# A change to a kernel

A Trainium2 kernel in raw Bass. Each change is traced through the code before it is run; then its result is given, and at the end why.

## The inputs

From the reference program:

~~~python
D_MODEL = 1024
BATCH = 1
SEQ = 512
DEPTH = 1
CTX_LEN = 256
GRID_W = 64
CHUNK = 64
EPS = 1e-6
GLA_HEADS = 4
GLA_DK = 64
GLA_DV = 128
GLA_INNER = GLA_HEADS * GLA_DV
GLA_RANK = 16
GLA_GATE_NORM = 16.0
SSD_HEADS = 8
SSD_P = 64
SSD_N = 64
SSD_GROUPS = 2
SSD_INNER = SSD_HEADS * SSD_P
SSD_CONV_DIM = SSD_INNER + 2 * SSD_GROUPS * SSD_N
CONV_K = 3
D_MIX = GLA_INNER + SSD_INNER
D_FF = -(-8 * D_MODEL // (3 * 256)) * 256
PROJ_SIZES = (GLA_HEADS * GLA_DK, GLA_HEADS * GLA_DK, GLA_INNER, GLA_INNER, 2 * GLA_RANK,
              SSD_INNER, SSD_CONV_DIM, 2 * SSD_HEADS)
D_IN_PROJ = sum(PROJ_SIZES)
PROJ_SPLITS = tuple(int(s) for s in np.cumsum(PROJ_SIZES)[:-1])
DEPTH_2 = 2
N_BRANCH = 4
BRANCH_WIDTH = 256
HEAD_DIM = 64
N_HEADS = BRANCH_WIDTH // HEAD_DIM
MLA_Q_RANK = 256
MLA_KV_RANK = 128
MLA_NOPE_DIM = 64
MLA_ROPE_DIM = 32
MLA_V_DIM = BRANCH_WIDTH // N_HEADS
ROPE_BASE = 10000.0
CONV_CH = BRANCH_WIDTH
CONV_WIDTH = 31
FORGET_BIAS_INIT = 3.0
TOP_K = 2
def setup_inputs(seed=0):
    out = dict(first_inputs(seed))
    for name, value in second_inputs(seed + 1).items():
        if name != "x":
            out[name + "_2"] = value
    return out
def setup_inputs(seed=0):
    import zlib
    import numpy as np
    out = dict(_drawn_inputs(seed))
    spreads = {}
    factors = {'conv_b': 4.02,
     'gla_bg_f': 2.769,
     'gla_bg_b': 2.969,
     'b_gate_2': 8.0,
     'b_forget_2': 56.232,
     'mla_q_norm_2': 8.0,
     'mla_kv_norm_2': 8.0,
     'conv_b_2': 6.546,
     'conv_ln_g_2': 7.291,
     'conv_ln_b_2': 8.0,
     'b_router_group_2': 4.623,
     'b_router_expert_2': 6.121}
    for name, (base, spread) in spreads.items():
        noise = np.random.default_rng([zlib.crc32(name.encode()), seed]).standard_normal(out[name].shape)
        drawn = base * np.exp(spread * noise) if base else spread * noise
        out[name] = jnp.asarray(drawn.astype(out[name].dtype))
    for name, factor in factors.items():
        out[name] = (out[name] * factor).astype(out[name].dtype)
    return out
~~~

## The kernel

This version passes the check below. Parts that the changes do not touch are left out, as marked.

~~~python
# ... lines 1 to 4 stand in the diff
F32R = mybir.dt.float32r
I32 = mybir.dt.int32
U32 = mybir.dt.uint32
ALU = mybir.AluOpType
ACT = mybir.ActivationFunctionType
AX = mybir.AxisListType
P = 128
D = 1024
KD = D // P
LAT, CTX = 512, 256
LT, CT = LAT // P, CTX // P
NT = LT + CT
HB = 512
EPS_A = 1e-6
GH, GK, GV = 4, 64, 128
GR = 16
GATE_NORM = 16.0
SH, SP_, SN = 8, 64, 64
SG = 2
FF = 2816
FT = FF // P
ROWS, GW = LAT // 64, 64
CONV_T = 6
# ... lines 28 to 36 left out
NE, EF = 32, 256
GROUPS, PER_GROUP = 4, 8
CAP = 80
OVER = (2 * LAT - 1) // CAP
# ... lines 41 to 46 stand in the diff
    with ExitStack() as ctx:
        def sb(name, shape, dt=F32):
            return ctx.enter_context(nc.sbuf_tensor(name, shape, dt))
        ring_sems, block_sems, layer_sems = {}, {}, {}
        inside = {"now": False}
        RING = {"chunk_free", "all_done", "set_back", "clearing", "out_done",
                "tab_zero", "tab_put", "tab_in", "ov_in", "y_fill", "xg_in0", "xg_in1", "comb_in"} | {f"chunk_in{n}" for n in range(SLOTS)}
        def S(name):
            table = ring_sems if name in RING else layer_sems if inside["now"] else block_sems
            if name not in table:
                spare = [s for n, s in block_sems.items() if n not in taken] if table is layer_sems else []
                if spare:
                    n = next(n for n in block_sems if n not in taken)
                    taken.add(n)
                    table[name] = block_sems[n]
                else:
                    table[name] = ctx.enter_context(nc.semaphore(name if table is not layer_sems else "layer_" + name))
            return table[name]
# ... lines 65 to 71 left out
        ps = ctx.enter_context(nc.psum_tensor("banks", [P, 8, HB], F32))
# ... lines 73 to 78 left out
        with ExitStack() as place:
            hT, ring, arena = large("", F32, place)
        hT_r, ring_r, arena_r = large("_parts", F32R, ctx)
        ident = sb("ident", [P, P])
# ... lines 83 to 86 left out
        ones = sb("ones", [P, P])
# ... lines 88 to 111 left out
        def rendezvous(eng, name):
            passed[name] = passed.get(name, 0) + 1
            eng.drain().then_inc(S("stage_done"), 1)
            eng.wait_ge(S("stage_done"), 4 * passed[name])
        def mm(out, pairs):
            pairs = list(pairs)
            for i, (l, r) in enumerate(pairs):
                last = nc.tensor.matmul(out, l, r, start=(i == 0), stop=(i == len(pairs) - 1))
            return last
# ... lines 121 to 147 left out
        def split_hi(act, n, q, it, s):
# ... lines 149 to 151 left out
            nc.scalar.activation(hi_unit(s[1]), unit_of(ring, n, q), ACT.Copy).then_inc(S("unit_hi"), 1)
        def split_lo(dve, n, q, s):
            dve.wait_ge(S("unit_hi"), s[0] + 1)
            nc.vector.tensor_tensor(unit_of(ring_r, n, q), unit_of(ring, n, q), hi_unit(s[1]).bitcast(F32), ALU.subtract).then_inc(S("unit_lo"), 1)
        def parts_hi(act, name, hi, src):
            for h, x in zip(hi, src):
                nc.scalar.activation(h, x, ACT.Copy).then_inc(S(name + "_hi"), 1)
        def parts_lo(dve, name, hi, src, lo, at=0):
            for i, (h, x, l) in enumerate(zip(hi, src, lo)):
                dve.wait_ge(S(name + "_hi"), at + i + 1)
                nc.vector.tensor_tensor(l, x, h.bitcast(F32), ALU.subtract).then_inc(S(name + "_lo"), 1)
        def load(sp, n, it, halves):
            sp.wait_ge(S("chunk_free"), n + 1 + SLOTS * it)
            for dst, src in halves:
                sp.dma_start(dst, src).then_inc(S(f"chunk_in{n % SLOTS}"), 16)
        def landed(pe, n, it):
            pe.wait_ge(S(f"chunk_in{n % SLOTS}"), 32 * (n // SLOTS + 1) + 32 * it)
# ... lines 169 to 173 left out
        def A(at, *shape):
            return cut(at, *shape)[0]
# ... lines 176 to 187 left out
        qk = A(2048, NT, 512)
        v_gla = A(5120, NT, 512)
        r_silu = A(8192, LT, 512)
        z_silu = A(10240, LT, 512)
        g_log = A(12288, NT, 512)
# ... lines 193 to 195 left out
        d_skip = A(15568, SH)
        img = A(15616, CONV_T, ROWS + 2, GW + 2)
        line = A(15616 + 3960, CONV_T, CTX + 2)
# ... lines 199 to 201 left out
        dt_b = A(23684, 16)
        sp_t1 = A(23700, 512)
        sp_t2 = A(24212, 512)
# ... lines 205 to 211 stand in the diff
        g_ek = A(22272, 256)
        g_q = A(22528, 256)
        g_k = A(22784, 256)
        g_kT = A(23040, 2, P)
        g_qz = A(23296, GH, P)
        g_att = A(23808, GH, P)
# ... lines 218 to 234 stand in the diff
        y_out = A(8192, LT, D)
        hid = A(2048, FT, LAT)
        ffn_sil = A(13312, 2, HB)
        f_out = A(18432, LT, D)
        xf_hat = A(14336, LT, D)
        up_x_hi = [A_r(18432 + LAT * k, LAT) for k in range(KD)]
        hT_lat = [hT[:, k, 0:LAT] for k in range(KD)]
        hT_lo = [hT_r[:, k, 0:LAT] for k in range(KD)]
# ... lines 243 to 267 left out
        def mod_act(act):
# ... lines 269 to 281 left out
            act.wait_ge(S("mod_free"), SLOTS + 12)
            act.dma_start(mod_tmp[0:96, :], mod_row[0:2, :].rearrange("r (k p) -> r k p", p=P)).then_inc(S("mod_turned"), 16)
        def mod_pe(pe):
            pe.sem_inc(S("chunk_free"), SLOTS)
            pe.wait_ge(S("cond_in"), 32)
            nc.tensor.transpose(ps[:, 5, 0:16], mod_tmp[0:16, :], ident[0:16, 0:16]).then_inc(S("cond_acc"), 1)
            pe.wait_ge(S("cond_silu"), 1)
            pe.sem_inc(S("mod_acc"), 1)
            for it, u in rounds(pe, 12, SLOTS):
                landed(pe, N_MOD + u, it)
                pe.wait_ge(S("mod_free"), it * SLOTS + u + 1)
                mm(ps[0:2, u, :], [(c_silu[:, k, :], slot(N_MOD + u)[:, k, :]) for k in range(KD)]).then_inc(S("mod_acc"), 1)
                pe.drain().then_inc(S("chunk_free"), 1)
# ... lines 295 to 298 left out
            nc.tensor.transpose(ps[:, 4, 96:192], mod_tmp[0:96, :], ident[0:96, 0:96]).then_inc(S("cols_acc"), 1)
# ... lines 300 to 304 left out
        def mod_dve(dve):
            V = nc.vector
            dve.wait_ge(S("small_in"), 7 * 16)
            dve.sem_inc(S("mod_free"), SLOTS)
            for it, u in rounds(dve, 12, SLOTS):
                dve.wait_ge(S("mod_acc"), it * SLOTS + u + 2)
                at = bass.ds(it * (SLOTS * HB) + u * HB, HB)
                V.tensor_tensor(mod_row[0:2, at], ps[0:2, u, :], mod_bias[0:2, at], ALU.add).then_inc(S("mod_free"), 1)
# ... lines 313 to 321 left out
            for r, chunk, g in ((0, 1, 0), (1, 1, 0), (0, 4, 8)):
                at = 48 * r + 8 * chunk
# ... lines 324 to 327 left out
        def rms_act(act, name, rows, junk):
# ... lines 329 to 332 left out
            nc.scalar.activation(stat[:, 8:8 + n], stat[:, 0:n], ACT.Sqrt, bias=eps_a[:, :], scale=1.0 / D).then_inc(S(name + "_rms"), 1)
# ... lines 334 to 361 left out
        def modulated(chunk):
            def write(k, t0, w, src):
                r = 48 if t0 >= LT else 0
                return nc.scalar.activation(hT[:, k, t0 * P:t0 * P + w], src, ACT.Identity,
                                            scale=cols[:, r + 8 * (chunk + 1) + k:r + 8 * (chunk + 1) + k + 1],
# ... lines 367 to 374 left out
        tok_of = lambda i: slice(i * P, (i + 1) * P)
# ... lines 376 to 384 left out
        def proj_pe(pe):
# ... lines 386 to 390 left out
            for c, i, c0, w in row_jobs:
                if c != chunk:
                    if chunk >= 0:
                        pe.drain().then_inc(S("chunk_free"), 1)
                    landed(pe, N_IN + c, 0)
                    chunk = c
                mm(ps[:, bank(), 0:w], [(hT[:, k, tok_of(i)], slot(N_IN + c)[:, k, c0:c0 + w]) for k in range(KD)]).then_inc(S("proj_acc"), 1)
                g += 1
            for c, k0, w in col_jobs:
                if c != chunk:
                    pe.drain().then_inc(S("chunk_free"), 1)
                    landed(pe, N_IN + c, 0)
                    chunk = c
                for s0, sw in strips:
                    mm(ps[:, bank(), 0:sw], [(slot(N_IN + c)[:, k, k0 * P:(k0 + 1) * P], hT[:, k, s0:s0 + sw]) for k in range(KD)]).then_inc(S("proj_acc"), 1)
                    g += 1
            for d in range(2):
                for s0, sw in strips:
                    mm(ps[0:GR, bank(), 0:sw], [(slot(N_IN + 5)[:, k, 272 + GR * d:272 + GR * (d + 1)], hT[:, k, s0:s0 + sw]) for k in range(KD)]).then_inc(S("proj_acc"), 1)
                    g += 1
            pe.wait_ge(S("gate_in"), 8 * 16)
            for i in range(NT):
# ... lines 413 to 419 stand in the diff
                    pe.wait_ge(S("logit_free"), i - 1)
                for d in range(2):
                    last = mm(ps[:, 4 + i % 2, 256 * d:256 * (d + 1)],
                              [(lr_t[0:GR, d, tok_of(i)], gate_w[0:GR, d, :]), (ones[0:1, :], gate_b[0:1, 256 * d:256 * (d + 1)])])
                last.then_inc(S("logit_acc"), 1)
        def proj_act(act):
            for d, n in enumerate(("f", "b")):
                act.dma_start(gate_w[0:GR, d, :], t["gla_wg_" + n][0]).then_inc(S("gate_in"), 16)
                act.dma_start(gate_b[0:1, 256 * d:256 * (d + 1)], t["gla_bg_" + n]).then_inc(S("gate_in"), 16)
                act.dma_start(dt_b[0:1, SH * d:SH * (d + 1)], t["dt_bias_" + n]).then_inc(S("gate_in"), 16)
                act.dma_start(a_neg[:, SH * d:SH * (d + 1)], t["a_log_" + n].broadcast_to([P, SH])).then_inc(S("gate_in"), 16)
            act.dma_start(d_skip, t["d_skip"].broadcast_to([P, SH])).then_inc(S("skip_in"), 16)
# ... lines 432 to 434 left out
            for c, i, c0, w in row_jobs:
                act.wait_ge(S("proj_acc"), g + 1)
                nc.scalar.activation(dsts[c][:, i, c0:c0 + w], ps[:, g % 4, 0:w], ACT.Silu if c in (2, 3) else ACT.Copy).then_inc(S("proj_free"), 1)
                g += 1
            for k in range(CONV_T):
                act.wait_ge(S("proj_acc"), g + 1)
                nc.scalar.activation(img[:, k, 1:ROWS + 1, 1:GW + 1], ps[:, g % 4, :].rearrange("p (a b) -> p a b", b=GW), ACT.Copy).then_inc(S("proj_free"), 1)
                g += 1
                act.wait_ge(S("proj_acc"), g + 1)
                nc.scalar.activation(line[:, k, 1:CTX + 1], ps[:, g % 4, 0:CTX], ACT.Copy).then_inc(S("proj_free"), 1)
                g += 1
            act.drain().then_inc(S("img_full"), 1)
            for d in range(2):
                for s0, sw in strips:
                    act.wait_ge(S("proj_acc"), g + 1)
                    nc.scalar.activation(lr_t[0:GR, d, s0:s0 + sw], ps[0:GR, g % 4, 0:sw], ACT.Copy).then_inc(S("proj_free"), 1)
                    g += 1
            for i in range(NT):
                act.wait_ge(S("proj_acc"), g + 1)
                nc.scalar.activation(dt_sp[:, i, :], ps[:, g % 4, 0:16], ACT.Copy).then_inc(S("proj_free"), 1)
# ... lines 455 to 478 left out
        def proj_dve(dve):
            V = nc.vector
            for i in range(NT):
                dve.wait_ge(S("logit_log"), i + 1)
                V.scalar_tensor_tensor(g_log[:, i, :], ps[:, 4 + i % 2, :], 0.0, sp_t2, ALU.min, ALU.subtract).then_inc(S("logit_free"), 1)
            dve.drain()
            flat = dt_sp.rearrange("p a b -> p (a b)")
# ... lines 486 to 505 left out
            for k in range(CONV_T):
                lat = xbc[:, k, 0:LAT].rearrange("p (a b) -> p a b", b=GW)
                ctxl = xbc[:, k, LAT:LAT + CTX]
                for n, (dy, dx) in enumerate(pairs):
                    wcol = convw_c[:, 6 * (3 * dy + dx) + k:6 * (3 * dy + dx) + k + 1]
                    src = img[:, k, dy:dy + ROWS, dx:dx + GW]
                    if n == 0:
                        V.tensor_scalar(lat, src, wcol, None, ALU.mult)
                    else:
                        V.scalar_tensor_tensor(lat, src, wcol, lat, ALU.mult, ALU.add)
# ... lines 516 to 521 left out
                    else:
                        V.scalar_tensor_tensor(ctxl, src, wcol, ctxl, ALU.mult, ALU.add)
                    done = dve.drain()
# ... lines 525 to 614 stand in the diff
                    pe.wait_ge(S("xb_free"), i - 1)
                b = 2 * (i % 2)
                for k in range(4):
                    nc.tensor.transpose(ps[:, b, k * P:(k + 1) * P], xbc[:, k, tok_of(i)], ident[:, :])
                nc.tensor.transpose(ps[:, b + 1, 0:P], xbc[:, 4, tok_of(i)], ident[:, :]).then_inc(S("xb_acc"), 1)
            pe.wait_ge(S("cz_full"), 1)
            for i in range(LT):
                if i >= 2:
                    pe.wait_ge(S("sc_free"), i - 1)
                for g in range(SG):
                    last = mm(ps[:, 4 + i % 2, g * P:(g + 1) * P], [(xbc[:, 4, tok_of(i)], s_cz[:, g, tok_of(i)])])
                last.then_inc(S("sc_acc"), 1)
        def ssd_prep_act(act):
            A_ = nc.scalar.activation
            for i in range(NT):
                act.wait_ge(S("xb_acc"), i + 1)
                b = 2 * (i % 2)
                A_(xb_tok[:, i, 0:512], ps[:, b, :], ACT.Copy)
                A_(xb_tok[:, i, 512:640], ps[:, b + 1, 0:P], ACT.Copy).then_inc(S("xb_free"), 1)
            for i in range(LT):
                act.wait_ge(S("sc_acc"), i + 1)
                A_(s_sc[:, i, :, :], ps[:, 4 + i % 2, 0:256].rearrange("p (a b) -> p a b", a=SG), ACT.Copy).then_inc(S("sc_free"), 1)
        def ssd_prep_dve(dve):
            V = nc.vector
            V.memset(s_cz, 0.0)
            dve.drain()
# ... lines 641 to 725 stand in the diff
                for g in range(SG):
                    r = slice(64 * g, 64 * (g + 1))
                    st = s_st[r, :].rearrange("p (h k) -> p h k", h=4)
                    V.tensor_tensor(st, st, s_sm[r, 32 + 4 * g:36 + 4 * g][:, :, None].to_broadcast([64, 4, 64]), ALU.mult)
# ... lines 730 to 737 stand in the diff
            v3 = lambda a, k: a.rearrange("p t (h k) -> p t h k", k=k)
            f3 = lambda a, k: a.rearrange("p (h k) -> p h k", k=k)
            V.tensor_tensor(sq, y_gla.rearrange("p t k -> p (t k)"), y_gla.rearrange("p t k -> p (t k)"), ALU.mult)
            dve.drain()
            V.tensor_reduce(stat[:, 0:16], f3(sq, GV), AX.X, ALU.add)
            dve.drain()
            dve.wait_ge(S("skip_in"), 16)
            for i in range(LT):
                V.tensor_tensor(f3(sq[:, 512 * i:512 * (i + 1)], 64), f3(xb_tok[:, i, 0:512], 64), heads(d_skip, SH, 64), ALU.mult)
            dve.drain()
            V.tensor_tensor(y_ssd, y_ssd, sq.rearrange("p (t k) -> p t k", t=LT), ALU.add)
            dve.drain()
            V.tensor_tensor(y_ssd, y_ssd, z_silu, ALU.mult)
# ... lines 751 to 770 left out
        def merge_act(act):
# ... lines 772 to 774 left out
            nc.scalar.activation(stat[:, 24:40], stat[:, 0:16], ACT.Sqrt, bias=eps_a[:, :], scale=1.0 / GV)
            nc.scalar.activation(stat[:, 40:48], stat[:, 16:24], ACT.Sqrt, bias=eps_a[:, :], scale=1.0 / 256).then_inc(S("merge_rms"), 1)
            turn_act(act, "o_turn", LT, plain)
        def plain(k, t0, w, src):
            return nc.scalar.activation(hT[:, k, t0 * P:t0 * P + w], src, ACT.Copy)
        def out_sp(sp):
# ... lines 781 to 786 stand in the diff
                landed(pe, N_OUT + j, 0)
                for i in range(LT):
                    last = mm(ps[:, 2 * i + j, :], [(hT[:, k, tok_of(i)], slot(N_OUT + j)[:, k, :]) for k in range(KD)])
# ... lines 790 to 793 left out
                pe.drain().then_inc(S("chunk_free"), 1)
        def out_act(act):
            for j in range(2):
                for i in range(LT):
                    act.wait_ge(S("mix_acc"), 4 * j + i + 1)
                    nc.scalar.activation(y_out[:, i, j * HB:(j + 1) * HB], ps[:, 2 * i + j, :], ACT.Copy)
# ... lines 800 to 813 left out
        def up_sp(sp):
            for it, u in rounds(sp, UP, SLOTS):
                n = N_GU + u if not isinstance(it, int) else N_GU + it * SLOTS + u
                r = it if not isinstance(it, int) else 0
                at = bass.ds(it * (SLOTS * 256) + u * 256, 256)
# ... lines 819 to 822 left out
        def up_pe(pe):
            pe.wait_ge(S("ffn_turn_free"), KD)
            pe.sem_inc(S("unit_used"), 2)
            pe.wait_ge(S("up_x_lo"), KD)
            for it, u in rounds(pe, UP, SLOTS):
                n, r = up_chunk(it, u)
                for q in range(4):
                    pe.wait_ge(S("unit_lo"), it * (4 * SLOTS) + 4 * u + q + 1)
                    for f in range(2):
                        b = 4 * (u % 2) + 2 * f
                        if q == 0:
                            pe.wait_ge(S("ffn_free"), it * (2 * SLOTS) + 2 * u + f + 1)
# ... lines 835 to 843 left out
                pe.drain().then_inc(S("chunk_free"), 1)
# ... lines 845 to 884 left out
        def down_pe(pe):
            for k in range(FT):
# ... lines 887 to 893 left out
                if f == 1:
                    pe.drain().then_inc(S("chunk_free"), 1)
# ... lines 896 to 1031 left out
        def rope_act(act):
            for at in range(0, OVER * CAP, LAT):
                n = min(LAT, OVER * CAP - at)
                act.dma_start(y_rows[NE * CAP + at:NE * CAP + at + n, :], t["x"][0][0:n, :]).then_inc(S("y_fill"), 16)
# ... lines 1036 to 1041 left out
        def rope_pe(pe):
            pe.wait_ge(S("pos_float"), 1)
            nc.tensor.transpose(ps[:, 0, 0:LT], pos_f[:, :], ident[0:LT, 0:LT]).then_inc(S("pos_acc"), 1)
# ... lines 1045 to 1085 left out
        def mla_pe(pe, R):
            pe.wait_ge(S("rows_in"), 7 * 16)
            nc.tensor.transpose(ps[:, 7, 0:103], rows_tmp[0:103, :], ident[0:103, 0:103]).then_inc(S("c2_acc"), 1)
            pe.sem_inc(S("x_ready"), LT)
            turn_pe(pe, "x_turn", x_res, LT, "x_ready")
            pe.wait_ge(S("x_turn_free"), KD)
            landed(pe, N_Z0, R)
            for i in range(LT):
                mm(ps[:, 2 + i, 0:420], [(hT[:, k, tok_of(i)], slot(N_Z0)[:, k, 0:420]) for k in range(KD)]).then_inc(S("z0_acc"), 1)
            pe.drain().then_inc(S("chunk_free"), 1)
# ... lines 1096 to 1098 left out
            for i in range(LT):
                mm(ps[:, 2 + i, 0:384], [(cq_t[:, k, tok_of(i)], slot(N_UQ)[:, k, 0:384]) for k in range(2)]).then_inc(S("uq_acc"), 1)
            for i in range(LT):
                pe.wait_ge(S("uq_free"), i + 1)
                mm(ps[:, 2 + i, :], [(ckv_t[:, tok_of(i)], slot(N_UQ)[:, 2, :])]).then_inc(S("uq_acc"), 1)
            pe.drain().then_inc(S("chunk_free"), 1)
# ... lines 1105 to 1113 left out
        def mla_act(act):
# ... lines 1115 to 1125 left out
            A_(stat[:, 12:16], stat[:, 4:8], ACT.Sqrt, bias=eps_b[:, :], scale=1.0 / 128).then_inc(S("z0_rms"), 1)
# ... lines 1127 to 1138 left out
            for i in range(LT):
                act.wait_ge(S("uq_acc"), i + 1)
                A_(q_raw[:, i, :, :], ps[:, 2 + i, 0:384].rearrange("p (h d) -> p h d", h=H2), ACT.Copy).then_inc(S("uq_free"), 1)
# ... lines 1142 to 1148 left out
            for g in range(2 * H2):
                act.wait_ge(S("mqk_acc"), g + 1)
                A_((mq_t, mk_t)[g % 2][0:MD, g // 2, :], ps[0:MD, 6 + g % 2, :], ACT.Copy).then_inc(S("mqk_free"), 1)
        def mla_dve(dve):
# ... lines 1153 to 1158 left out
            V.tensor_tensor(f_log[:, :, :], z0[:, :, 416:420], f_bias[:, None, :].to_broadcast([P, LT, H2]), ALU.add).then_inc(S("f_biased"), 1)
# ... lines 1160 to 1206 left out
        def soft_pe(pe, nm, q, k, v, p, pt, row=None):
            def scores(u):
# ... lines 1209 to 1216 left out
                nc.tensor.matmul(ps[:, u % 2, w - P:w], ident[:, :], causal[:, :], start=False, stop=True).then_inc(S(nm + "_acc"), 1)
# ... lines 1218 to 1237 left out
        def soft_act(act, nm, p, pt, scale, branch):
            def turned(u):
# ... lines 1240 to 1243 left out
                nc.scalar.activation(pt[h % 2][:, 0:i + 1, tok_of(i)], ps[:, 2 + u % 2, 0:(i + 1) * P].rearrange("p (a b) -> p a b", b=P),
                                     ACT.Copy).then_inc(S(nm + "_ptc"), 1)
# ... lines 1246 to 1259 left out
        def soft_dve(dve, nm, p, scale):
            V = nc.vector
            for u in range(UNITS):
# ... lines 1263 to 1267 left out
                V.tensor_scalar(stat[:, c:c + 1], stat[:, 4 + c:5 + c], -scale, None, ALU.mult).then_inc(S(nm + "_max"), 1)
# ... lines 1269 to 1273 left out
        def pj_pe(pe, R):
            pe.sem_inc(S("unit_used"), 2)
            for c, (n, tiles) in enumerate(pj_jobs):
# ... lines 1277 to 1294 left out
                pe.drain().then_inc(S("chunk_free"), 1)
# ... lines 1296 to 1504 left out
        def gate_pe(pe, R):
            pe.wait_ge(S("wbr_in"), 4 * 16)
            for j in range(8):
                br, half = divmod(j, 2)
                n = N_GT + j
                for q in range(4):
# ... lines 1511 to 1513 left out
                    for d in range(4):
# ... lines 1515 to 1519 left out
                        if q == 3:
                            c0 = half * HB + d * P
                            mm(ps[:, 4 + d, :], [(w_br[:, br, k, c0:c0 + P], yT[:, br, k, :]) for k in range(2)]).then_inc(S("gt_acc"), 1)
# ... lines 1523 to 1525 left out
                pe.drain().then_inc(S("chunk_free"), 1)
            pe.wait_ge(S("gt_free"), 32)
            for j in range(2):
# ... lines 1529 to 1541 left out
                pe.drain().then_inc(S("chunk_free"), 1)
# ... lines 1543 to 1631 left out
        def route_act(act, lay):
# ... lines 1633 to 1641 left out
            A_(gex, gex, ACT.Exp).then_inc(S("lg_exp"), 1)
            act.wait_ge(S("e_diff"), 1)
            A_(e_w[:, 1, :], e_w[:, 1, :], ACT.Exp).then_inc(S("e_exp"), 1)
        def route_pe(pe):
            pe.sem_inc(S("m_ready"), LT)
            turn_pe(pe, "m_turn", x_res, LT, "m_ready")
            pe.wait_ge(S("m_turn_free"), KD)
# ... lines 1649 to 1655 left out
            mm(ps[:, 3, 128:160], [(ones[:, :], ohs[:, j, :]) for j in range(LT)]).then_inc(S("rank_acc"), 1)
        def route_dve(dve):
# ... lines 1658 to 1671 left out
            V.tensor_tensor(gex, lg[:, :, 0:4], gmx[:, :, 0:1].to_broadcast([P, LT, 4]), ALU.subtract).then_inc(S("lg_shift"), 1)
# ... lines 1673 to 1690 left out
            V.tensor_tensor(e_w[:, 1, :], emx[:, :, 1], emx[:, :, 0], ALU.subtract).then_inc(S("e_diff"), 1)
# ... lines 1692 to 1795 left out
        def experts_sp(sp, lay, R):
# ... lines 1797 to 1810 left out
            with sp.If(n_over > 0):
                sp.wait_ge(S("chunk_free"), N_B + B_CHUNKS + SLOTS + SLOTS * R)
# ... lines 1813 to 1826 left out
        def experts_pe(pe, lay, R):
# ... lines 1828 to 1842 left out
            def up(b, c, n, it):
# ... lines 1844 to 1847 left out
                pe.drain().then_inc(S("chunk_free"), 1)
            def down(b, c, n, it):
# ... lines 1850 to 1855 left out
                pe.drain().then_inc(S("chunk_free"), 1)
# ... lines 1857 to 2017 left out
        def _(sp):
# ... lines 2019 to 2029 left out
        def _(pe):
            rendezvous(pe, "pe")
            mod_pe(pe)
            rendezvous(pe, "pe")
            turn_pe(pe, "pre_turn", x_hat, NT, "pre_hat")
# ... lines 2035 to 2045 stand in the diff
            turn_pe(pe, "ffn_turn", xf_hat, LT, "ffn_hat")
            rendezvous(pe, "pe")
            up_pe(pe)
# ... lines 2049 to 2076 left out
        def _(act):
            rendezvous(act, "act")
            mod_act(act)
            rendezvous(act, "act")
            act.wait_ge(S("x_in"), 32)
            rms_act(act, "pre", pre_rows, mod_bias[:, 0:D])
            turn_act(act, "pre_turn", NT, modulated(0))
# ... lines 2084 to 2094 stand in the diff
            rendezvous(act, "act")
            rms_act(act, "ffn", ffn_rows, sq[:, 0:D])
            turn_act(act, "ffn_turn", LT, modulated(3))
# ... lines 2098 to 2133 left out
        def _(dve):
            rendezvous(dve, "dve")
            mod_dve(dve)
            rendezvous(dve, "dve")
            rms_dve(dve, "pre", pre_rows, x_hat)
# ... lines 2139 to 2149 stand in the diff
            rendezvous(dve, "dve")
            rms_dve(dve, "ffn", ffn_rows, xf_hat)
            rendezvous(dve, "dve")
# ... lines 2153 to 2184 left out
        def _(pool):
            consts_pool(pool)
            rendezvous(pool, "pool")
# ... lines 2188 to 2194 stand in the diff
            set_back(pool, "pool", 0, list(block_sems.values()))
            with in_layer("pool"), pool.Fori(0, LAYERS, 1) as lay:
                for _ in range(2):
                    rendezvous(pool, "pool")
                pj_pool(pool)
                for _ in range(2):
# ... lines 2201 to 2231 left out
~~~

## The check

Each version is built for the chip and then run in the instruction-level simulator with its race detector on. The run must end, and the outputs must be finite and agree with the reference within bounds. A version can fail by a data race, a semaphore race, a deadlock, NaN or inf, wrong values, a read of memory that it has not written, or a refusal by the build. The simulator fills memory that was never written with NaN and refuses most reads of bytes that still belong to an earlier tile.

## Change 1, to the kernel above

~~~diff
--- before.py
+++ after.py
@@ -1,4 +1,5 @@
 from contextlib import ExitStack, contextmanager
+import numpy as np
 import concourse.bass as bass
 from concourse import mybir
 F32 = mybir.dt.float32
@@ -41,6 +42,7 @@
 XBLK = NE + OVER
 NEG = -1.0e30
 SLOTS = 4
+LENT = 17
 A_CHUNKS = 12 + 6 + 2 + 11 + 11
 B_CHUNKS = 5 + 1 + 8 + 2 + 2 * NE
 def build(nc, t):
@@ -205,7 +207,6 @@
         xbc = hT[:, 0:CONV_T, :]
         xb_tok = A(15616, NT, 640)
         y_gla = A(19456, LT, 512)
-        y_ssd = A(2048, LT, 512)
         g_half = A(21504, 256)
         g_dist = A(21760, 256)
         g_eq = A(22016, 256)
@@ -218,17 +219,24 @@
         g_s = A(24320, 2, P)
         g_sd = A(24576, 2, P)
         g_ecol = A(24832, 2)
-        s_cz = A(4096, SG, LAT)
-        s_sc = A(5120, LT, SG, P)
-        s_w = A(6144, SH, P)
-        s_xdt = A(7168, 512)
-        s_xw = A(7680, 512)
-        s_au = A(12288, SH, P)
-        s_l = A(13312, SH, P)
-        s_y = A(14336, 512)
-        s_scm = A(14848, SG, P)
-        s_st = A(15104, 256)
-        s_sm = A(21504, 64)
+        def flat(mem, at, *shape):
+            v = mem[:, at:at + int(np.prod(shape))]
+            return v if len(shape) == 1 else v.rearrange("p (a b) -> p a b", a=shape[0])
+        hT_end = hT[:, CONV_T:KD, :].rearrange("p k n -> p (k n)")
+        hT_front = hT[:, 0:CONV_T, :].rearrange("p k n -> p (k n)")
+        lent = ring[:, LENT % SLOTS, :, :].rearrange("p k n -> p (k n)")
+        s_cz = flat(hT_end, 0, SG, LAT)
+        s_scm = flat(hT_end, 1024, SG, P)
+        s_st = flat(hT_end, 1280, 256)
+        y_ssd = flat(hT_front, 0, LT, 512)
+        s_w = flat(hT_front, 2048, SH, P)
+        s_au = flat(hT_front, 3072, SH, P)
+        s_xdt = flat(hT_front, 4096, 512)
+        s_sc = lent[:, 0:1024].rearrange("p (a b c) -> p a b c", a=LT, b=SG)
+        s_l = flat(lent, 1024, SH, P)
+        s_xw = flat(lent, 2048, 512)
+        s_y = flat(lent, 2560, 512)
+        s_sm = flat(lent, 3072, 64)
         o_mix = A(4096, LT, D)
         sq = A(21504, 2048)
         norm_rows = A(23552, 640)
@@ -413,7 +421,6 @@
                 mm(ps[:, bank(), 0:16], [(hT[:, k, tok_of(i)], slot(N_IN + 5)[:, k, 256:272]) for k in range(KD)]
                    + [(ones[0:1, :], dt_b[0:1, :])]).then_inc(S("proj_acc"), 1)
                 g += 1
-            pe.drain().then_inc(S("chunk_free"), 1)
             pe.wait_ge(S("proj_free"), g)
             for i in range(NT):
                 if i >= 2:
@@ -525,90 +532,6 @@
                 done.then_inc(S("conv_acc"), 1)
         SCAN = [(0, 4), (0, 5), (0, 0), (0, 1), (0, 2), (0, 3), (1, 5), (1, 4), (1, 3), (1, 2), (1, 1), (1, 0)]
         up_to = (u_le, u_ge)
-        def gla_pe(pe):
-            m = 0
-            for n, (d, i) in enumerate(SCAN):
-                g = g_log[:, i, 256 * d:256 * (d + 1)]
-                mm(ps[:, 0, 0:256], [(up_to[d][:, :], g)])
-                mm(ps[:, 0, 256:512], [(ones[:, :], g)])
-                for j in range(2):
-                    last = mm(ps[:, 1, j:j + 1], [(g[:, j * P:(j + 1) * P], ones[:, 0:1])])
-                last.then_inc(S("gla_cum"), 1)
-                pe.wait_ge(S("gla_qk"), n + 1)
-                if i < LT:
-                    for j in range(2):
-                        nc.tensor.transpose(ps[:, 2, j * P:(j + 1) * P], g_k[:, j * P:(j + 1) * P], ident[:, :])
-                        last = nc.tensor.transpose(ps[:, 2, 256 + j * P:256 + (j + 1) * P], g_q[:, j * P:(j + 1) * P], ident[:, :])
-                    last.then_inc(S("gla_turn"), 1)
-                for j in range(2):
-                    last = mm(ps[:, 5, 256 * j:256 * (j + 1)], [(g_k[:, j * P:(j + 1) * P], v_gla[:, i, 256 * j:256 * (j + 1)])])
-                last.then_inc(S("gla_kv"), 1)
-                if i < LT:
-                    m += 1
-                    pe.wait_ge(S("gla_kq"), m)
-                    for h in range(GH):
-                        last = mm(ps[:, 3, h * P:(h + 1) * P], [(g_kT[:, h // 2, :], g_qz[:, h, :])])
-                    last.then_inc(S("gla_att"), 1)
-                    pe.wait_ge(S("gla_attm"), m)
-                    for h in range(GH):
-                        last = mm(ps[:, 4, h * P:(h + 1) * P], [(g_att[:, h, :], v_gla[:, i, h * GV:(h + 1) * GV]),
-                                                               (g_qz[:, h, :], g_sd[:, h // 2, :])])
-                    last.then_inc(S("gla_out"), 1)
-        def gla_act(act):
-            A_ = nc.scalar.activation
-            m = 0
-            for n, (d, i) in enumerate(SCAN):
-                act.wait_ge(S("gla_cum"), n + 1)
-                if n:
-                    act.wait_ge(S("gla_state"), n)
-                A_(g_half, ps[:, 0, 256:512], ACT.Copy, scale=0.5)
-                A_(g_ecol, ps[:, 1, 0:2], ACT.Exp, scale=0.5 / GATE_NORM).then_inc(S("gla_half"), 1)
-                act.wait_ge(S("gla_dist"), n + 1)
-                A_(g_eq, g_dist, ACT.Exp, scale=1.0 / GATE_NORM)
-                A_(g_ek, g_dist, ACT.Exp, scale=-1.0 / GATE_NORM).then_inc(S("gla_exp"), 1)
-                if i < LT:
-                    m += 1
-                    act.wait_ge(S("gla_turn"), m)
-                    A_(g_kT, ps[:, 2, 0:256].rearrange("p (a b) -> p a b", a=2), ACT.Copy)
-                    for e in range(2):
-                        r = slice(64 * e, 64 * (e + 1))
-                        last = A_(g_qz[r, e::2, :], ps[r, 2, 256:512].rearrange("p (a b) -> p a b", a=2), ACT.Copy)
-                    last.then_inc(S("gla_kq"), 1)
-        def gla_dve(dve):
-            V = nc.vector
-            V.memset(g_qz, 0.0)
-            m = 0
-            for n, (d, i) in enumerate(SCAN):
-                if n % 6 == 0:
-                    V.memset(g_s, 0.0)
-                    dve.drain()
-                dve.wait_ge(S("gla_half"), n + 1)
-                V.tensor_tensor(g_dist, ps[:, 0, 0:256], g_half, ALU.subtract).then_inc(S("gla_dist"), 1)
-                for j in range(2):
-                    V.tensor_scalar(g_sd[:, j, :], g_s[:, j, :], g_ecol[:, j:j + 1], None, ALU.mult)
-                dve.wait_ge(S("gla_exp"), n + 1)
-                if i < LT:
-                    V.scalar_tensor_tensor(g_q, qk[:, i, 0:256], GK ** -0.5, g_eq, ALU.mult, ALU.mult)
-                V.tensor_tensor(g_k, qk[:, i, 256:512], g_ek, ALU.mult)
-                dve.drain().then_inc(S("gla_qk"), 1)
-                if i < LT:
-                    m += 1
-                    dve.wait_ge(S("gla_att"), m)
-                    V.tensor_tensor(g_att, ps[:, 3, :].rearrange("p (h k) -> p h k", h=GH),
-                                    up_to[d][:, None, :].to_broadcast([P, GH, P]), ALU.mult).then_inc(S("gla_attm"), 1)
-                    dve.wait_ge(S("gla_out"), m)
-                    if d == 0:
-                        V.tensor_copy(y_gla[:, i, :], ps[:, 4, :])
-                    else:
-                        V.tensor_tensor(y_gla[:, i, :], y_gla[:, i, :], ps[:, 4, :], ALU.add)
-                dve.wait_ge(S("gla_kv"), n + 1)
-                for e in range(2):
-                    r = slice(64 * e, 64 * (e + 1))
-                    V.tensor_tensor(g_s[r, :, :], g_sd[r, :, :], ps[r, 5, :].rearrange("p (a b) -> p a b", a=2)[:, :, P * e:P * (e + 1)], ALU.add)
-                dve.drain()
-                for j in range(2):
-                    V.tensor_scalar(g_s[:, j, :], g_s[:, j, :], g_ecol[:, j:j + 1], None, ALU.mult)
-                dve.drain().then_inc(S("gla_state"), 1)
         def ssd_prep_pe(pe):
             for i in range(NT):
                 if i >= 2:
@@ -641,85 +564,141 @@
             V.tensor_copy(s_cz[0:64, 0, :], xbc[0:64, 5, 0:LAT])
             V.tensor_copy(s_cz[64:128, 1, :], xbc[64:128, 5, 0:LAT])
             dve.drain().then_inc(S("cz_full"), 1)
-        def ssd_pe(pe):
+        def heads(v, n, w):
+            return v[:, :, None].to_broadcast([P, n, w])
+        def scan_pe(pe):
             m = 0
             for n, (d, i) in enumerate(SCAN):
+                lat = i < LT
+                m += lat
+                g = g_log[:, i, 256 * d:256 * (d + 1)]
+                mm(ps[:, 0, 0:256], [(up_to[d][:, :], g)])
+                mm(ps[:, 0, 256:512], [(ones[:, :], g)])
+                for j in range(2):
+                    last = mm(ps[:, 7, j:j + 1], [(g[:, j * P:(j + 1) * P], ones[:, 0:1])])
+                last.then_inc(S("gla_cum"), 1)
                 a = dt_a[:, i, SH * d:SH * (d + 1)]
-                if i < LT:
-                    m += 1
+                if lat:
                     pe.wait_ge(S("ssd_au"), m)
                     for b in range(2):
-                        mm(ps[:, b, :], [(ones[:, :], s_au[:, 4 * b:4 * (b + 1), :].rearrange("p a b -> p (a b)"))])
-                mm(ps[:, 2, 0:8], [(up_to[d][:, :], a)])
-                mm(ps[:, 2, 8:16], [(ones[:, :], a)]).then_inc(S("ssd_cum"), 1)
+                        mm(ps[:, 4 + b, :], [(ones[:, :], s_au[:, 4 * b:4 * (b + 1), :].rearrange("p a b -> p (a b)"))])
+                mm(ps[:, 3, 0:8], [(up_to[d][:, :], a)])
+                mm(ps[:, 3, 8:16], [(ones[:, :], a)]).then_inc(S("ssd_cum"), 1)
+                pe.wait_ge(S("gla_qk"), n + 1)
+                if lat:
+                    for j in range(2):
+                        nc.tensor.transpose(ps[:, 7, j * P:(j + 1) * P], g_k[:, j * P:(j + 1) * P], ident[:, :])
+                        last = nc.tensor.transpose(ps[:, 7, 256 + j * P:256 + (j + 1) * P], g_q[:, j * P:(j + 1) * P], ident[:, :])
+                    last.then_inc(S("gla_turn"), 1)
+                for j in range(2):
+                    last = mm(ps[:, 2, 256 * j:256 * (j + 1)], [(g_k[:, j * P:(j + 1) * P], v_gla[:, i, 256 * j:256 * (j + 1)])])
+                last.then_inc(S("gla_kv"), 1)
                 pe.wait_ge(S("ssd_xw"), n + 1)
-                mm(ps[:, 5, :], [(xb_tok[:, i, 512:640], s_xw)]).then_inc(S("ssd_bx"), 1)
-                if i < LT:
-                    pe.wait_ge(S("ssd_w"), m)
-                    for h in range(SH):
-                        mm(ps[:, 3, 64 * h:64 * (h + 1)], [(s_w[:, h, :], s_xdt[:, 64 * h:64 * (h + 1)])])
-                    for g in range(SG):
-                        last = mm(ps[:, 4, 256 * g:256 * (g + 1)], [(s_cz[:, g, tok_of(i)], s_st)])
-                    last.then_inc(S("ssd_y"), 1)
-        def ssd_act(act):
+                mm(ps[:, 6, :], [(xb_tok[:, i, 512:640], s_xw)]).then_inc(S("ssd_bx"), 1)
+                if not lat:
+                    continue
+                pe.wait_ge(S("gla_kq"), m)
+                for h in range(GH):
+                    last = mm(ps[:, 0, h * P:(h + 1) * P], [(g_kT[:, h // 2, :], g_qz[:, h, :])])
+                last.then_inc(S("gla_att"), 1)
+                pe.wait_ge(S("ssd_w"), m)
+                for h in range(SH):
+                    mm(ps[:, 4, 64 * h:64 * (h + 1)], [(s_w[:, h, :], s_xdt[:, 64 * h:64 * (h + 1)])])
+                for g in range(SG):
+                    last = mm(ps[:, 5, 256 * g:256 * (g + 1)], [(s_cz[:, g, tok_of(i)], s_st)])
+                last.then_inc(S("ssd_y"), 1)
+                pe.wait_ge(S("gla_attm"), m)
+                for h in range(GH):
+                    last = mm(ps[:, 1, h * P:(h + 1) * P], [(g_att[:, h, :], v_gla[:, i, h * GV:(h + 1) * GV]),
+                                                           (g_qz[:, h, :], g_sd[:, h // 2, :])])
+                last.then_inc(S("gla_out"), 1)
+        def scan_act(act):
             A_ = nc.scalar.activation
             m = 0
             for n, (d, i) in enumerate(SCAN):
+                lat = i < LT
+                m += lat
+                act.wait_ge(S("gla_cum"), n + 1)
+                if n:
+                    act.wait_ge(S("gla_state"), n)
+                A_(g_half, ps[:, 0, 256:512], ACT.Copy, scale=0.5)
+                A_(g_ecol, ps[:, 7, 0:2], ACT.Exp, scale=0.5 / GATE_NORM).then_inc(S("gla_half"), 1)
                 act.wait_ge(S("ssd_cum"), n + 1)
                 if n:
                     act.wait_ge(S("ssd_state"), n)
-                A_(s_sm[:, 0:16], ps[:, 2, 0:16], ACT.Copy)
+                A_(s_sm[:, 0:16], ps[:, 3, 0:16], ACT.Copy)
                 act.drain()
                 A_(s_sm[:, 16:24], s_sm[:, 0:8], ACT.Exp)
                 A_(s_sm[:, 32:40], s_sm[:, 8:16], ACT.Exp).then_inc(S("ssd_small"), 1)
+                act.wait_ge(S("gla_dist"), n + 1)
+                A_(g_eq, g_dist, ACT.Exp, scale=1.0 / GATE_NORM)
+                A_(g_ek, g_dist, ACT.Exp, scale=-1.0 / GATE_NORM).then_inc(S("gla_exp"), 1)
                 act.wait_ge(S("ssd_wd"), n + 1)
                 A_(s_sm[:, 24:32], s_sm[:, 24:32], ACT.Exp).then_inc(S("ssd_wexp"), 1)
-                if i < LT:
-                    m += 1
-                    act.wait_ge(S("ssd_seg"), m)
-                    A_(s_l, s_l, ACT.Exp).then_inc(S("ssd_l"), 1)
-        def heads(v, n, w):
-            return v[:, :, None].to_broadcast([P, n, w])
-        def ssd_dve(dve):
+                if not lat:
+                    continue
+                act.wait_ge(S("ssd_seg"), m)
+                A_(s_l, s_l, ACT.Exp).then_inc(S("ssd_l"), 1)
+                act.wait_ge(S("gla_turn"), m)
+                A_(g_kT, ps[:, 7, 0:256].rearrange("p (a b) -> p a b", a=2), ACT.Copy)
+                for e in range(2):
+                    r = slice(64 * e, 64 * (e + 1))
+                    last = A_(g_qz[r, e::2, :], ps[r, 7, 256:512].rearrange("p (a b) -> p a b", a=2), ACT.Copy)
+                last.then_inc(S("gla_kq"), 1)
+        def scan_dve(dve):
             V = nc.vector
+            V.memset(g_qz, 0.0)
             m = 0
             for n, (d, i) in enumerate(SCAN):
                 lat = i < LT
+                m += lat
                 if n % 6 == 0:
+                    V.memset(g_s, 0.0)
                     V.memset(s_st, 0.0)
                     dve.drain()
                 dt = dt_sp[:, i, SH * d:SH * (d + 1)]
                 xs = xb_tok[:, i, 0:512].rearrange("p (h k) -> p h k", h=SH)
                 if lat:
-                    m += 1
                     V.tensor_tensor(s_au, up_to[d][:, None, :].to_broadcast([P, SH, P]),
                                     heads(dt_a[:, i, SH * d:SH * (d + 1)], SH, P), ALU.mult).then_inc(S("ssd_au"), 1)
-                    V.tensor_tensor(s_xdt.rearrange("p (h k) -> p h k", h=SH), xs, heads(dt, SH, 64), ALU.mult)
-                    V.tensor_tensor(s_scm, s_sc[:, i, :, :], up_to[d][:, None, :].to_broadcast([P, SG, P]), ALU.mult)
+                dve.wait_ge(S("gla_half"), n + 1)
+                V.tensor_tensor(g_dist, ps[:, 0, 0:256], g_half, ALU.subtract).then_inc(S("gla_dist"), 1)
+                for j in range(2):
+                    V.tensor_scalar(g_sd[:, j, :], g_s[:, j, :], g_ecol[:, j:j + 1], None, ALU.mult)
                 dve.wait_ge(S("ssd_small"), n + 1)
                 V.tensor_tensor(s_sm[:, 24:32], s_sm[:, 8:16], s_sm[:, 0:8], ALU.subtract).then_inc(S("ssd_wd"), 1)
                 if lat:
-                    V.tensor_tensor(s_l, ps[:, 0:2, :].rearrange("p a (h k) -> p (a h) k", k=P), heads(s_sm[:, 0:8], SH, P), ALU.subtract)
+                    V.tensor_tensor(s_l, ps[:, 4:6, :].rearrange("p a (h k) -> p (a h) k", k=P), heads(s_sm[:, 0:8], SH, P), ALU.subtract)
                     dve.drain()
                     V.tensor_scalar(s_l, s_l, 0.0, None, ALU.min).then_inc(S("ssd_seg"), 1)
+                dve.wait_ge(S("gla_exp"), n + 1)
+                if lat:
+                    V.scalar_tensor_tensor(g_q, qk[:, i, 0:256], GK ** -0.5, g_eq, ALU.mult, ALU.mult)
+                V.tensor_tensor(g_k, qk[:, i, 256:512], g_ek, ALU.mult)
+                dve.drain().then_inc(S("gla_qk"), 1)
                 dve.wait_ge(S("ssd_wexp"), n + 1)
                 V.tensor_tensor(s_sm[:, 24:32], s_sm[:, 24:32], dt, ALU.mult)
                 dve.drain()
                 V.tensor_tensor(s_xw.rearrange("p (h k) -> p h k", h=SH), xs, heads(s_sm[:, 24:32], SH, 64), ALU.mult).then_inc(S("ssd_xw"), 1)
                 if lat:
+                    V.tensor_tensor(s_xdt.rearrange("p (h k) -> p h k", h=SH), xs, heads(dt, SH, 64), ALU.mult)
+                    V.tensor_tensor(s_scm, s_sc[:, i, :, :], up_to[d][:, None, :].to_broadcast([P, SG, P]), ALU.mult)
                     dve.wait_ge(S("ssd_l"), m)
                     for g in range(SG):
                         last = V.tensor_tensor(s_w[:, 4 * g:4 * (g + 1), :], s_l[:, 4 * g:4 * (g + 1), :],
                                                s_scm[:, g:g + 1, :].to_broadcast([P, 4, P]), ALU.mult)
                     last.then_inc(S("ssd_w"), 1)
+                    dve.wait_ge(S("gla_att"), m)
+                    V.tensor_tensor(g_att, ps[:, 0, :].rearrange("p (h k) -> p h k", h=GH),
+                                    up_to[d][:, None, :].to_broadcast([P, GH, P]), ALU.mult).then_inc(S("gla_attm"), 1)
                     dve.wait_ge(S("ssd_y"), m)
-                    V.tensor_tensor(s_y.rearrange("p (h k) -> p h k", h=SH), ps[:, 4, :].rearrange("p (h k) -> p h k", h=SH),
+                    V.tensor_tensor(s_y.rearrange("p (h k) -> p h k", h=SH), ps[:, 5, :].rearrange("p (h k) -> p h k", h=SH),
                                     heads(s_sm[:, 16:24], SH, 64), ALU.mult)
                     dve.drain()
                     if d == 0:
-                        V.tensor_tensor(y_ssd[:, i, :], s_y, ps[:, 3, :], ALU.add)
+                        V.tensor_tensor(y_ssd[:, i, :], s_y, ps[:, 4, :], ALU.add)
                     else:
-                        V.tensor_tensor(s_y, s_y, ps[:, 3, :], ALU.add)
+                        V.tensor_tensor(s_y, s_y, ps[:, 4, :], ALU.add)
                         dve.drain()
                         V.tensor_tensor(y_ssd[:, i, :], y_ssd[:, i, :], s_y, ALU.add)
                 dve.wait_ge(S("ssd_bx"), n + 1)
@@ -730,8 +709,22 @@
                 dve.drain()
                 for g in range(SG):
                     r = slice(64 * g, 64 * (g + 1))
-                    V.tensor_tensor(s_st[r, :], s_st[r, :], ps[r, 5, 256 * g:256 * (g + 1)], ALU.add)
+                    V.tensor_tensor(s_st[r, :], s_st[r, :], ps[r, 6, 256 * g:256 * (g + 1)], ALU.add)
                 dve.drain().then_inc(S("ssd_state"), 1)
+                if lat:
+                    dve.wait_ge(S("gla_out"), m)
+                    if d == 0:
+                        V.tensor_copy(y_gla[:, i, :], ps[:, 1, :])
+                    else:
+                        V.tensor_tensor(y_gla[:, i, :], y_gla[:, i, :], ps[:, 1, :], ALU.add)
+                dve.wait_ge(S("gla_kv"), n + 1)
+                for e in range(2):
+                    r = slice(64 * e, 64 * (e + 1))
+                    V.tensor_tensor(g_s[r, :, :], g_sd[r, :, :], ps[r, 2, :].rearrange("p (a b) -> p a b", a=2)[:, :, P * e:P * (e + 1)], ALU.add)
+                dve.drain()
+                for j in range(2):
+                    V.tensor_scalar(g_s[:, j, :], g_s[:, j, :], g_ecol[:, j:j + 1], None, ALU.mult)
+                dve.drain().then_inc(S("gla_state"), 1)
         N_OUT = 18
         def merge_dve(dve):
             V = nc.vector
@@ -781,6 +774,7 @@
             for j in range(2):
                 load(sp, N_OUT + j, 0, wsplit(N_OUT + j, t["w_out"][0][:, j * HB:(j + 1) * HB], HB))
         def out_pe(pe):
+            pe.drain().then_inc(S("chunk_free"), 1)
             turn_pe(pe, "o_turn", o_mix, LT, "merged")
             pe.wait_ge(S("o_turn_free"), KD)
             for j in range(2):
@@ -2035,11 +2029,9 @@
             rendezvous(pe, "pe")
             proj_pe(pe)
             rendezvous(pe, "pe")
-            gla_pe(pe)
-            rendezvous(pe, "pe")
             ssd_prep_pe(pe)
             rendezvous(pe, "pe")
-            ssd_pe(pe)
+            scan_pe(pe)
             rendezvous(pe, "pe")
             out_pe(pe)
             rendezvous(pe, "pe")
@@ -2084,11 +2076,9 @@
             rendezvous(act, "act")
             proj_act(act)
             rendezvous(act, "act")
-            gla_act(act)
-            rendezvous(act, "act")
             ssd_prep_act(act)
             rendezvous(act, "act")
-            ssd_act(act)
+            scan_act(act)
             rendezvous(act, "act")
             merge_act(act)
             out_act(act)
@@ -2139,11 +2129,9 @@
             rendezvous(dve, "dve")
             proj_dve(dve)
             rendezvous(dve, "dve")
-            gla_dve(dve)
-            rendezvous(dve, "dve")
             ssd_prep_dve(dve)
             rendezvous(dve, "dve")
-            ssd_dve(dve)
+            scan_dve(dve)
             rendezvous(dve, "dve")
             merge_dve(dve)
             post_dve(dve, "mix", y_out, 0)
@@ -2188,7 +2176,7 @@
             rendezvous(pool, "pool")
             rendezvous(pool, "pool")
             proj_pool(pool)
-            for _ in range(8):
+            for _ in range(7):
                 rendezvous(pool, "pool")
             rope_pool(pool)
             rendezvous(pool, "pool")
~~~

### Trace

1. Hunks in order.
   - Imports `np`; adds `LENT = 17`.
   - Drops the arena views of `y_ssd` and all `s_*`; adds `flat`, `hT_end`, `hT_front` and `lent`, and places those buffers in hT and ring slot 17 % 4 = 1.
   - `proj_pe` loses `pe.drain().then_inc(S("chunk_free"), 1)`.
   - `gla_pe`, `gla_act` and `gla_dve` go.
   - `ssd_pe`, `ssd_act` and `ssd_dve` become `scan_pe`, `scan_act` and `scan_dve`, with banks 0-7 renumbered and both recurrences interleaved over the 12 entries of `SCAN`.
   - The tail of the vector loop reads bank 6 for `s_st`, then takes the GLA output from bank 1 and the state from bank 2.
   - `out_pe` gains the moved `chunk_free` increment.
   - pe, act and dve each lose one rendezvous; pool goes from 8 to 7.

2. Extents. Each hT row block is 768 wide. `hT_end` holds 2 * 768 = 1536: `s_cz` 0-1024, `s_scm` 1024-1280, `s_st` 1280-1536. `hT_front` holds 6 * 768 = 4608: `y_ssd` 0-2048, `s_w` to 3072, `s_au` to 4096, `s_xdt` to 4608. A slot is 8 * 512 = 4096, and `s_sm` ends at 3136. All fit without overlap.

3. Is hT still live? `xbc` is `hT[:, 0:CONV_T, :]`, read by the transposes and score matmuls of `ssd_prep_pe`; the scan writes there only after the next rendezvous. `s_cz` goes into blocks 6-7 during prep, after the projection's rendezvous. During the scan `qk` (2048-5120), `v_gla` (5120-8192) and `g_log` (12288-15360) must survive: the old `y_ssd`, `s_cz`, `s_w`, `s_au`, `s_l` and `s_st` views on them are gone. `xb_tok` ends at 19456, where `y_gla` starts. Closed by those offsets.

4. Is slot 1 refilled too early? `load` waits `chunk_free >= n + 1`, with 4 granted at the start. Chunk 21, the next user of slot 1, needs 22, or 18 releases; the eighteenth is chunk 17's. It now comes in `out_pe`, after the rendezvous that closes the scan. Chunks 18 and 19 need 15 and 16 releases, already given, so `out_pe` does not wait on itself. No deadlock, and the borrowed slot is safe.

5. Rendezvous. Four engines add to `stage_done`; each of pe, act and dve loses one call, and pool's loop loses one. Counts agree.

6. PSUM reuse, n = 0 (tile 4, not lat), n = 2 (tile 0, m = 1), n = 3 and n = 11 (tile 0, m = 8).
   - Bank 0 takes the cumulative sums, then at a lat trip the scores. Scores follow `gla_kq`, hence `gla_turn` and `gla_qk`, after `g_half` and `g_dist` were read. Sums at n + 1 follow `gla_attm` m, incremented by the reader.
   - Bank 7 is read into `g_ecol` before `gla_half`; the transposes wait `gla_qk`. Its next sums follow `gla_kq`.
   - Banks 4-5: `s_l` is read before `ssd_seg`, then `ssd_l`, then `ssd_w`, which PE waits for before writing y there. The next `s_au` matmuls wait `ssd_au` m + 1, issued by DVE after the y reads and several drains.
   - Bank 3 is reused after `ssd_xw`, which follows `ssd_small`. Bank 6 is rewritten at n + 1 after `ssd_xw` n + 2, behind DVE's drain to `ssd_state`. Bank 2 likewise follows `gla_qk`, behind `gla_state`. Bank 1 is rewritten after a later `gla_attm`, following DVE's read of it.

   At n = 11 every m-indexed wait asks 8 and eight lat trips supply it. No bank conflict found.

7. Cycle across engines at n = 2? DVE: `ssd_au`; waits `gla_half` 3; gives `gla_dist`; waits `ssd_small` 3; gives `ssd_wd` and `ssd_seg`; waits `gla_exp`. ACT gives in the order half, small, exp, wexp, l, kq, and needs only cum, `ssd_cum`, dist, wd, seg and turn. PE's `ssd_cum` needs only `ssd_au`. PE's `gla_turn` needs `gla_qk`, given before DVE waits `ssd_wexp`. `gla_att`, `ssd_y` and `gla_out` follow in the order DVE asks. No cycle.

8. Cross-engine buffers. `g_q`/`g_k` are rewritten after `gla_kv`; `g_sd` and `g_att` after `gla_out`; `s_w` and `s_xdt` after `ssd_y`; `g_half` and `g_ecol` after `gla_state`; `s_sm` after `ssd_state`. `g_qz` is zeroed by DVE, and ACT first writes it at n = 2, behind drains. All closed.

9. Same-engine reads on DVE, since the block order changed. `g_sd` is written early and read in the tail, with `dve.drain().then_inc(S("gla_qk"), 1)` between. `s_l` is followed by a drain before the min. `s_xw` follows a drain after `s_sm[:, 24:32]`. `s_y` has drains.

   `s_scm` has moved. Before, it was written ahead of `dve.wait_ge(S("ssd_small"), n + 1)`, and the drain after the `s_l` subtract lay between it and `s_w`. Now the run is: the `s_xw` multiply; the `s_xdt` multiply; `V.tensor_tensor(s_scm, s_sc[:, i, :, :], ...)`; `dve.wait_ge(S("ssd_l"), m)`; then the `s_w` multiply reading `s_scm[:, g:g + 1, :]`. No drain stands there, and the `s_scm` write carries no increment.

10. Does the wait on `ssd_l` order it after all? `ssd_l` comes from ACT's `A_(s_l, s_l, ACT.Exp)`, which waits `ssd_seg`. DVE gives `ssd_seg` on the min, several instructions before `s_scm`. So `ssd_l` m can be reached before `s_scm` is even issued, and the wait says nothing about it. The Trainium skill's Vector engine page states that the pipeline flush does not make a same-engine read-after-write safe without a semaphore: the tail of the writer's output can be read stale. One intervening DVE op removed the effect measured there, but none intervenes before the first `s_w`; a wait is handled by the sequencer alone.

11. First trip where it bites: n = 2, m = 1, g = 0. DVE writes `s_scm` (256 columns) and next reads `s_scm[:, 0:1, :]`; then g = 1 reads the rest. It recurs on all eight lat trips. The visible scan and convolution code puts a drain between dependent DVE instructions, including `s_st`, `s_y` and `s_l`, so this pair is an omission from the move. `s_xdt`, read by PE after `ssd_w`, is behind later DVE instructions and a semaphore on the last; it is less exposed.

12. Merge. `y_ssd` sits in hT while `plain` writes hT for the turn. `turn_pe` waits on `merged`; its body and the tail of `merge_dve` are left out, so nothing is concluded there.

13. Ranking: the unordered write and read of `s_scm` on DVE is present on every schedule and is met at the first lat trip. Wrong values could follow on the chip, but a race detector meets the missing order first. The forecast is a data race in SBUF on `s_scm`.

Verdict before the run: it fails with a data race (chance of passing: 7 in 100).

### Result

The version failed with a data race.

~~~text
RaceCondition: Single-core race (core 0)
READ(hT) without proper synchronization with prior op WRITE(hT) which is DVE instruction #168, but this READ is only synchronized with DVE instructions through #165.
Prior Instruction I-7991 : DVE TensorTensor out=[dt.float32@hT_set+5632:[[6144, 128], [1, 256]]] in=[dt.float32@ring_set+4096:[[16384, 128], [1, 256]], dt.float32@u_le_set:[[128, 128], [0, 2], [1, 128]]] op=AluOpType.mult 
Current Instruction I-7993 : DVE TensorTensor wait:S[ssd_l]>=1 out=[dt.float32@hT_set+2048:[[6144, 128], [1, 512]]] in=[dt.float32@ring_set+5120:[[16384, 128], [1, 512]], dt.float32@hT_set+5632:[[6144, 128], [0, 4], [1, 128]]] op=AluOpType.mult 
~~~

## Trying a fix

Steps 9 to 11 found this. I-7991 (#168) writes `s_scm`, at `hT` offset 6 * 768 + 1024 = 5632; I-7993, waiting `ssd_l` 1, reads it, ordered only through #165. A drain after the write covers both `s_w` multiplies.

~~~diff
--- before.py
+++ after.py
@@ -684,4 +684,5 @@
                     V.tensor_tensor(s_xdt.rearrange("p (h k) -> p h k", h=SH), xs, heads(dt, SH, 64), ALU.mult)
                     V.tensor_tensor(s_scm, s_sc[:, i, :, :], up_to[d][:, None, :].to_broadcast([P, SG, P]), ALU.mult)
+                    dve.drain()
                     dve.wait_ge(S("ssd_l"), m)
                     for g in range(SG):
~~~

The drain completes `s_scm` before either `s_w` multiply on all eight lat trips, and adds no semaphore count, storage or cross-engine wait, so the cycle check still holds. The remaining risk is a fault that the early stop hid, above all in the merge: `y_ssd` now shares `hT` with the output of `plain`, and the code that orders them is partly left out. The other printed scan dependencies appear ordered, so a pass is likely. Chance of passing: 85 in 100.

The patched version passed the check.

The run confirms that one drain closes the reported pair and that the simulator finds nothing further in this version, `y_ssd` in `hT` during the merge included; the patched version was not run on a chip. The patch cures the fault. The interleaved scans and the lent slot remain, and the printed code shows no other place to mend.

## Why change 1 failed

The rule is that a DVE read of what DVE wrote needs a drain between them, or a wait on an increment by the write itself or by a later DVE compute instruction, directly or through another engine that had waited for that increment. The message applies it, and the Trainium skill's Vector engine page agrees that the pipeline flush alone does not make such a read safe.

In the first kernel the drain after the `s_l` subtract stood between the two.

Damage on a chip is not shown: the stale reads measured there were of a tile's tail and of a scalar operand, while the first `s_w` multiply reads the first 128 of 256 columns.

The trace in hindsight. The forecast before the first run was right, by the right cause. Step 9 decided it by noting that `s_scm` had moved past the drains, and step 10 by showing that `ssd_l` may be reached before `s_scm` is issued.

Step 7's claim that ACT "needs only" six semaphores is too strong: at n = 2 ACT also waits `gla_state` and `ssd_state`, which DVE gives at the end of the trip before, so its finding of no cycle stands.

Recounted: chunk 21 needs 22, or 18 releases beyond the initial 4; chunks 18 and 19 need 15 and 16; `SCAN` has eight lat trips, the last at n = 11 with m = 8; `s_sm` ends at 3136 of 4096.

Step 12 rested on left-out lines and concluded nothing. The patched version, which differs by one drain, settles that doubt and bears out steps 4 and 6 on the slot and the banks, for the simulator only.

To carry over. When a DVE write is moved later past drains, or its DVE reader earlier, check that a drain, or a wait on an increment by that write or a later DVE compute instruction (directly or through another engine that had waited for that increment), still stands between them. A wait on another engine's semaphore does not serve if that engine was released by an earlier DVE instruction.
